# Filler matmuls on the tensor engine around the routing phase, and later issue of the expert-row scatter and loads

A Trainium2 kernel in raw Bass, reviewed for correctness before it was run.

## The reference

~~~python
import math
import jax, jax.numpy as jnp
from jax import lax
import numpy as np
D_MODEL = 1024
BATCH = 1
SEQ = 256
DEPTH = 2
DEC_BATCH = 8
DEC_SEQ = 1
PAST_LEN = 2048
PAGE_SIZE = 128
N_RET_LAYERS = (DEPTH + 1) // 2
N_HG_LAYERS = DEPTH // 2
RET_HEADS = 4
RET_DK = D_MODEL // RET_HEADS
RET_DV = 2 * D_MODEL // RET_HEADS
RET_QK = RET_HEADS * RET_DK
RET_V = RET_HEADS * RET_DV
HG_EXPAND = 128
HG_HEADS = D_MODEL // HG_EXPAND
HG_DK = HG_EXPAND
HG_DV = D_MODEL // HG_HEADS
HG_W = HG_HEADS * HG_DK
D_FF = 2816
N_EXPERTS = 8
TOP_K = 2
D_FF_EXPERT = 3584
CHUNK = 64
ROPE_THETA = 10000.0
NORM_EPS = 1e-6
GN_EPS = 1e-5
kernel_name = "retnet_hgrn2_hybrid_moe_step"
F32 = jnp.float32
def rmsnorm(x, g, eps=NORM_EPS):
    xf = x.astype(F32)
    y = xf * lax.rsqrt(jnp.mean(xf * xf, axis=-1, keepdims=True) + eps)
    return (y * g.astype(F32)).astype(x.dtype)
def rotary(x, pos):
    half = x.shape[-1] // 2
    inv = jnp.power(ROPE_THETA, -jnp.arange(half, dtype=F32) / half)
    ang = pos[:, None] * inv[None, :]
    cos = jnp.cos(ang)[None, :, None, :]
    sin = jnp.sin(ang)[None, :, None, :]
    x1, x2 = x[..., :half], x[..., half:]
    return jnp.concatenate([x1 * cos - x2 * sin, x2 * cos + x1 * sin], axis=-1)
def to_chunks(a, c):
    b, l = a.shape[0], a.shape[1]
    return jnp.moveaxis(a.reshape(b, l // c, c, *a.shape[2:]), 1, 0)
def from_chunks(a):
    a = jnp.moveaxis(a, 0, 1)
    return a.reshape(a.shape[0], a.shape[1] * a.shape[2], *a.shape[3:])
def retention_scan(q, k, v, s0):
    l, h = q.shape[1], q.shape[2]
    c = math.gcd(l, CHUNK)
    log_gamma = jnp.log1p(-jnp.exp2(-5.0 - jnp.arange(h, dtype=F32)))
    t = jnp.arange(c, dtype=F32)
    rel = t[:, None] - t[None, :]
    causal = rel >= 0
    decay_mask = jnp.where(causal[None], jnp.exp(jnp.where(causal, rel, 0.0)[None] * log_gamma[:, None, None]), 0.0)
    decay_in = jnp.exp((t + 1.0)[:, None] * log_gamma[None, :])
    decay_out = jnp.exp((c - 1.0 - t)[:, None] * log_gamma[None, :])
    decay_chunk = jnp.exp(c * log_gamma)
    def step(s, xs):
        qc, kc, vc = xs
        scores = jnp.einsum('bthd,bshd->bhts', qc, kc) * decay_mask[None]
        o = jnp.einsum('bhts,bshe->bthe', scores, vc) + jnp.einsum('bthd,bhde->bthe', qc * decay_in[None, :, :, None], s)
        s_new = s * decay_chunk[None, :, None, None] + jnp.einsum('bshd,bshe->bhde', kc * decay_out[None, :, :, None], vc)
        return s_new, o
    s_fin, o = lax.scan(step, s0, (to_chunks(q, c), to_chunks(k, c), to_chunks(v, c)))
    return from_chunks(o), s_fin
def hgrn_scan(q, k, logf, i, s0):
    l = q.shape[1]
    c = math.gcd(l, CHUNK)
    tri = jnp.tril(jnp.ones((c, c), dtype=bool))
    def step(s, xs):
        qc, kc, gc, ic = xs
        b = jnp.cumsum(gc, axis=1)
        diff = b[:, :, None] - b[:, None, :]
        w = jnp.exp(jnp.where(tri[None, :, :, None, None], diff, -jnp.inf))
        a = jnp.einsum('bthd,btshd->bhts', qc, w * kc[:, None])
        o = jnp.einsum('bhts,bshe->bthe', a, ic) + jnp.einsum('bthd,bhde->bthe', qc * jnp.exp(b), s)
        b_last = b[:, -1]
        s_new = s * jnp.exp(b_last)[..., None] + jnp.einsum('bshd,bshe->bhde', kc * jnp.exp(b_last[:, None] - b), ic)
        return s_new, o
    xs = (to_chunks(q, c), to_chunks(k, c), to_chunks(logf, c), to_chunks(i, c))
    s_fin, o = lax.scan(step, s0, xs)
    return from_chunks(o), s_fin
def retention_mixer(h, w_in, gn_g, w_out, s0, pos):
    bsz, l, _ = h.shape
    proj = h @ w_in
    q, k, v, g = jnp.split(proj, [RET_QK, 2 * RET_QK, 2 * RET_QK + RET_V], axis=-1)
    q = rotary(q.reshape(bsz, l, RET_HEADS, RET_DK).astype(F32), pos)
    k = rotary(k.reshape(bsz, l, RET_HEADS, RET_DK).astype(F32), pos) * (RET_DK ** -0.5)
    v = v.reshape(bsz, l, RET_HEADS, RET_DV).astype(F32)
    o, s = retention_scan(q, k, v, s0.astype(F32))
    mu = jnp.mean(o, axis=-1, keepdims=True)
    var = jnp.mean(jnp.square(o - mu), axis=-1, keepdims=True)
    on = (o - mu) * lax.rsqrt(var + GN_EPS) * gn_g.astype(F32).reshape(RET_HEADS, RET_DV)
    o = (jax.nn.silu(g.astype(F32)) * on.reshape(bsz, l, RET_V)).astype(h.dtype)
    return o @ w_out, s
def hgrn_mixer(h, w_in, lb, norm_g, w_out, s0):
    bsz, l, _ = h.shape
    proj = h @ w_in
    q, f, i, g = jnp.split(proj, 4, axis=-1)
    q = jax.nn.silu(q.astype(F32)).reshape(bsz, l, HG_HEADS, HG_DK)
    forget = lb[None, None, :] + (1.0 - lb[None, None, :]) * jax.nn.sigmoid(f.astype(F32))
    k = (1.0 - forget).reshape(bsz, l, HG_HEADS, HG_DK)
    logf = jnp.log(forget).reshape(bsz, l, HG_HEADS, HG_DK)
    i = i.astype(F32).reshape(bsz, l, HG_HEADS, HG_DV)
    o, s = hgrn_scan(q, k, logf, i, s0.astype(F32))
    on = o * lax.rsqrt(jnp.mean(o * o, axis=-1, keepdims=True) + NORM_EPS) * norm_g.astype(F32).reshape(HG_HEADS, HG_DV)
    o = (jax.nn.silu(g.astype(F32)) * on.reshape(bsz, l, HG_HEADS * HG_DV)).astype(h.dtype)
    return o @ w_out, s
def swiglu(h, wg, wu, wd):
    return (jax.nn.silu(h @ wg) * (h @ wu)) @ wd
def moe_swiglu(h, router, wg, wu, wd):
    probs = jax.nn.softmax((h @ router).astype(F32), axis=-1)
    vals, idx = lax.top_k(probs, TOP_K)
    vals = vals / jnp.sum(vals, axis=-1, keepdims=True)
    combine = jnp.sum(jax.nn.one_hot(idx, N_EXPERTS, dtype=F32) * vals[..., None], axis=-2)
    out = jnp.zeros(h.shape, F32)
    for e in range(N_EXPERTS):
        out = out + combine[..., e:e + 1] * swiglu(h, wg[e], wu[e], wd[e]).astype(F32)
    return out.astype(h.dtype)
def trunk(x, ret_states, hg_states, pos, state_dtype,
          norm_mix_g, norm_ffn_g, final_norm_g, ret_w_in, ret_gn_g, ret_w_out,
          hg_w_in, hg_lb_param, hg_norm_g, hg_w_out, ffn_w_gate, ffn_w_up, ffn_w_down,
          moe_router, moe_w_gate, moe_w_up, moe_w_down):
    p = jax.nn.softmax(hg_lb_param.astype(F32), axis=0)
    lbs = jnp.cumsum(p, axis=0) - p[0:1]
    new_ret, new_hg = [], []
    for layer in range(DEPTH):
        j = layer // 2
        h = rmsnorm(x, norm_mix_g[layer])
        if layer % 2 == 0:
            out, s = retention_mixer(h, ret_w_in[j], ret_gn_g[j], ret_w_out[j], ret_states[j], pos)
            new_ret.append(s.astype(state_dtype))
        else:
            out, s = hgrn_mixer(h, hg_w_in[j], lbs[layer], hg_norm_g[j], hg_w_out[j], hg_states[j])
            new_hg.append(s.astype(state_dtype))
        x = x + out
        h = rmsnorm(x, norm_ffn_g[layer])
        if layer % 2 == 0:
            x = x + swiglu(h, ffn_w_gate[j], ffn_w_up[j], ffn_w_down[j])
        else:
            x = x + moe_swiglu(h, moe_router[j], moe_w_gate[j], moe_w_up[j], moe_w_down[j])
    return rmsnorm(x, final_norm_g), jnp.stack(new_ret), jnp.stack(new_hg)
def setup_inputs(seed: int = 0) -> dict:
    key = jax.random.key(seed)
    ks = jax.random.split(key, 24)
    nrm = lambda k, shape, s: jax.random.normal(k, shape, F32) * s
    d = D_MODEL
    return {
        "x_prompt": nrm(ks[0], (BATCH, SEQ, d), 1.0),
        "x_sample": nrm(ks[1], (DEC_BATCH, DEC_SEQ, d), 1.0),
        "state_retention": nrm(ks[2], (N_RET_LAYERS, DEC_BATCH, RET_HEADS, RET_DK, RET_DV), 0.1),
        "state_hgrn": nrm(ks[3], (N_HG_LAYERS, DEC_BATCH, HG_HEADS, HG_DK, HG_DV), 0.5),
        "norm_mix_g": 1.0 + nrm(ks[4], (DEPTH, d), 0.02),
        "norm_ffn_g": 1.0 + nrm(ks[5], (DEPTH, d), 0.02),
        "final_norm_g": 1.0 + nrm(ks[6], (d,), 0.02),
        "ret_w_in": nrm(ks[7], (N_RET_LAYERS, d, 2 * RET_QK + 2 * RET_V), d ** -0.5),
        "ret_gn_g": 1.0 + nrm(ks[8], (N_RET_LAYERS, RET_V), 0.02),
        "ret_w_out": nrm(ks[9], (N_RET_LAYERS, RET_V, d), RET_V ** -0.5),
        "hg_w_in": nrm(ks[10], (N_HG_LAYERS, d, 4 * HG_W), d ** -0.5),
        "hg_lb_param": 1.0 + nrm(ks[11], (DEPTH, HG_W), 0.1),
        "hg_norm_g": 1.0 + nrm(ks[12], (N_HG_LAYERS, HG_HEADS * HG_DV), 0.02),
        "hg_w_out": nrm(ks[13], (N_HG_LAYERS, HG_HEADS * HG_DV, d), (HG_HEADS * HG_DV) ** -0.5),
        "ffn_w_gate": nrm(ks[14], (N_RET_LAYERS, d, D_FF), d ** -0.5),
        "ffn_w_up": nrm(ks[15], (N_RET_LAYERS, d, D_FF), d ** -0.5),
        "ffn_w_down": nrm(ks[16], (N_RET_LAYERS, D_FF, d), D_FF ** -0.5),
        "moe_router": nrm(ks[17], (N_HG_LAYERS, d, N_EXPERTS), d ** -0.5),
        "moe_w_gate": nrm(ks[18], (N_HG_LAYERS, N_EXPERTS, d, D_FF_EXPERT), d ** -0.5),
        "moe_w_up": nrm(ks[19], (N_HG_LAYERS, N_EXPERTS, d, D_FF_EXPERT), d ** -0.5),
        "moe_w_down": nrm(ks[20], (N_HG_LAYERS, N_EXPERTS, D_FF_EXPERT, d), D_FF_EXPERT ** -0.5),
    }
def reference(x_prompt, x_sample, state_retention, state_hgrn, norm_mix_g, norm_ffn_g, final_norm_g,
              ret_w_in, ret_gn_g, ret_w_out, hg_w_in, hg_lb_param, hg_norm_g, hg_w_out,
              ffn_w_gate, ffn_w_up, ffn_w_down, moe_router, moe_w_gate, moe_w_up, moe_w_down):
    weights = (norm_mix_g, norm_ffn_g, final_norm_g, ret_w_in, ret_gn_g, ret_w_out,
               hg_w_in, hg_lb_param, hg_norm_g, hg_w_out, ffn_w_gate, ffn_w_up, ffn_w_down,
               moe_router, moe_w_gate, moe_w_up, moe_w_down)
    bp, lp = x_prompt.shape[0], x_prompt.shape[1]
    ls = x_sample.shape[1]
    ret0 = jnp.zeros((N_RET_LAYERS, bp, RET_HEADS, RET_DK, RET_DV), F32)
    hg0 = jnp.zeros((N_HG_LAYERS, bp, HG_HEADS, HG_DK, HG_DV), F32)
    pos_p = jnp.arange(lp, dtype=F32)
    y_prompt, ret_p, hg_p = trunk(x_prompt, ret0, hg0, pos_p, x_prompt.dtype, *weights)
    pos_s = PAST_LEN + jnp.arange(ls, dtype=F32)
    y_sample, ret_s, hg_s = trunk(x_sample, state_retention, state_hgrn, pos_s, state_retention.dtype, *weights)
    return (y_prompt, y_sample, ret_p, ret_s, hg_p, hg_s)
_drawn_inputs = setup_inputs
def setup_inputs(seed=0):
    import zlib
    import numpy as np
    out = dict(_drawn_inputs(seed))
    spreads = {}
    factors = {}
    for name, (base, spread) in spreads.items():
        noise = np.random.default_rng([zlib.crc32(name.encode()), seed]).standard_normal(out[name].shape)
        drawn = base * np.exp(spread * noise) if base else spread * noise
        out[name] = __import__('jax').numpy.asarray(drawn.astype(out[name].dtype))
    for name, factor in factors.items():
        out[name] = (out[name] * factor).astype(out[name].dtype)
    return out
~~~

## The kernel before

This version passed the check below.

Parts that the change does not touch are left out, as marked.

~~~python
from contextlib import ExitStack
import numpy as np
import concourse.bass as bass
from concourse import mybir
ALU = mybir.AluOpType
ACT = mybir.ActivationFunctionType
F32 = mybir.dt.float32
F32R = mybir.dt.float32r
I32 = mybir.dt.int32
U32 = mybir.dt.uint32
AX = mybir.AxisListType
P = 128
D = 1024
KD = D // P
NP_ = 256
NS = 8
NT = NP_ + NS
PAST = 2048
RH, RDK, RDV = 4, 256, 512
HH = 8
FF = 2816
FT = FF // P
NE, FE = 8, 3584
C = 96
ROUNDS = -(-NT // C)
YROWS = -(-(ROUNDS * NE + 2) * C // P) * P
CHUNK = 64
NEPS, GEPS = 1e-6, 1e-5
PIECE = 4096
RING = 7
DRING = 3
N_SLOT = 3
HI_SLOT = 4
MOE_SLOT = (0, 3, 5, 6, 1, 2, 4, RING)
MRING = len(MOE_SLOT)
FPL = 4
UNITS = 6
TG = C // 32
HALF = FE // 2
GW = HALF // 4
HB = HALF // P
EXPERT = tuple((kind, h, z) for h in range(2) for kind in ("g", "u") for z in range(4)) + \
    tuple(("d", h, z) for h in range(2) for z in range(4))
EP = len(EXPERT)
GROUP_PIECES = 4
CONST = {}
_at = 0
for _n, _w in (("ident", P), ("mean_d", P), ("eps", 2),
               ("cos", NT), ("sin", NT), ("dmask", RH * 256), ("dout", 2 * RH), ("osel", NS), ("mean_gn", P), ("ones", P), ("col_gn", 64), ("col_hg", 64), ("rowsel", 8 * P),
               ("ltri", P), ("slot", C), ("exp8", 8), ("valid", 3), ("reset", NP_), ("lvl", 7 * P), ("place", 1)):
    CONST[_n] = (_at, _at + _w)
    _at += _w
NCONST = _at
FIRST = CONST["cos"][0]
def constants():
# ... lines 56 to 83 left out
    put("osel", sel)
    put("ident", np.eye(P, dtype=f))
    put("mean_d", np.full((P, P), 1.0 / D, f))
    put("mean_gn", np.full((P, P), 1.0 / RDV, f))
# ... lines 88 to 106 left out
GAMMA = [float(np.float32(1.0 - 2.0 ** (-5 - h))) for h in range(RH)]
GAIN = (0, 16, 8)
GAIN3 = 24
VEC = {"mix": 0, "ffn": 16, "gn": 32, "hgn": 48, "lb": 56}
NVEC = 72
QK_TILES = [[2 * h, 2 * h + 1, 8 + 2 * h, 9 + 2 * h] for h in range(RH)]
PAIRS = NS * RH // 2
PAIR_TILE = [8 + 12 * p // 5 for p in range(PAIRS)]
TURN_TILE = [PAIR_TILE[4 * h + 3] + 2 for h in range(RH)]
# ... lines 116 to 119 left out
HG_STEP = (0, 1, 2, 3, 5, 6, 8, 9, 10, 11)
HG_LEVEL = (None, 8, 7, 0, 1, 2, 3, 4, 5, 6)
HG_TILE = [("hi", i) for i in range(8)] + [("hg", i) for i in range(8)]
HUNITS = 3
def products_after(t):
    return [p for p in range(len(HG_STEP)) if HG_STEP[p] == t]
def fills():
# ... lines 127 to 187 left out
    for t in range(16):
# ... lines 189 to 200 left out
        if t == 13:
            for j in range(2):
                add((("hs", j), 2 + j))
            add((("hvar", 0), 4))
    for h in range(HH):
# ... lines 206 to 225 left out
def hybrid_step(nc, ins, outs):
    FILL, BANKS = fills()
    with ExitStack() as ctx:
        def sb(name, shape, dt=F32, scope=ctx):
            return scope.enter_context(nc.sbuf_tensor(name, shape, dt))
        def sem(name):
            return ctx.enter_context(nc.semaphore(name))
        cst = sb("cst", [P, NCONST])
        vec = sb("vec", [P, NVEC])
        lbt = sb("lbt", [P, 8, 8])
# ... lines 236 to 267 left out
        ps = ctx.enter_context(nc.psum_tensor("ps", [P, 8, 512], F32))
        def piece(s):
            return ring[:, s * PIECE:(s + 1) * PIECE]
        def cc(name):
            a, b = CONST[name]
            return cst[:, a:b]
        ident, ones = cc("ident"), cc("ones")
        cos, sin = cc("cos"), cc("sin")
        dmask = cc("dmask").rearrange("p (h t) -> p h t", h=RH)
# ... lines 277 to 356 left out
        first_rows = part(earena, 6432, TG, 256)
        y_out = part(cst, CONST["ones"][0], TG, 512)
        g_row = cst[:, CONST["lvl"][0] - 128:CONST["lvl"][1]]
        frees_at = 9264
        gfin = cst[:, CONST["dmask"][0]:CONST["dmask"][1]]
        x_row = cst[:, CONST["lvl"][0] - 128:CONST["lvl"][0] + 640].rearrange("p (t n) -> p t n", t=TG)
        xe = part(xe_mem, 0, KD, C)
        g_group = part(hide_mem, 384, 1, 256)
        hide = [part(hide_mem, h * HB * C, HB, C) for h in range(2)]
        squares_at = [h_tok[:, 0, :], xe_mem[:, 0:D], hide_mem[:, 0:D]]
        RB = frees_at
# ... lines 368 to 409 left out
        y_scr = nc.dram_tensor("y_scr", (YROWS, D), F32)
# ... lines 411 to 477 left out
        x_row_in = sem("expert_x_rows_in")
        xe_ok = sem("expert_x_ready")
        gate_ok = sem("expert_silu_ready")
        mult_ok = sem("expert_hidden_multiplied")
# ... lines 482 to 501 left out
        def bank(name, parts=P):
            return ps[0:parts, FILL[name][0], :]
        def filled(eng, name):
            b, k = FILL[name]
# ... lines 506 to 534 left out
        HG_ORDER = (1, 0, 2, 3)
# ... lines 536 to 541 left out
        NDENSE = len(dense)
        LAST_READ = {0: ("hg", 7), 1: ("hw", 3), 2: ("hw", 7), N_SLOT: ("hg", 7), HI_SLOT: ("hw", 7)}
# ... lines 544 to 574 left out
        NB = len(blocks)
        DEPTH = {"wo": 16, "fd": FT}
        LAST_BLOCK = {}
# ... lines 578 to 580 left out
            if block_closes(n):
                filled(eng, blocks[n][0])
            else:
                eng.wait_ge(fw_used, sum(not block_closes(m) for m in range(n + 1)))
        def blocks_of(name):
            return [n for n in range(NB) if blocks[n][0] == name]
        def block_view(memory, n):
            _, _, off, w, nk, col, k0, k1, _ = blocks[n]
            v = memory[:, off:off + nk * w].rearrange("p (k n) -> p k n", k=nk)
            return v[:, k0:k1, col:col + P]
        def block_raw(n):
            return block_view(piece(where[blocks[n][1]]), n)
        def block_lo(n):
            return block_view(ring_lo[where[blocks[n][1]]], n)
        def block_hi(n):
            k = blocks[n][7] - blocks[n][6]
            return fw_hi[:, n % FPL, 0:P * k].rearrange("p (k n) -> p k n", k=k)
        def block_closes(n):
            return blocks[n][7] + blocks[n][8] == DEPTH.get(blocks[n][0][0], KD)
        moe_g = ins["moe_w_gate"][0].rearrange("e (p k) n -> p e k n", p=P)
        moe_u = ins["moe_w_up"][0].rearrange("e (p k) n -> p e k n", p=P)
        def moe_piece(t):
            s = MOE_SLOT[t % MRING]
            return last_slot[:, :] if s == RING else piece(s)
        def moe_blocks(kind, z):
            return 2 if kind != "d" else min(4, HB - 4 * z)
        def moe_source(e, kind, h, z):
            if kind == "d":
                rows = ins["moe_w_down"][0][bass.ds(e, 1), HALF * h:HALF * h + HALF, :]
                return rows.rearrange("e (p j) n -> p e (j n)", p=P)[:, :, PIECE * z:PIECE * z + D * moe_blocks(kind, z)]
            w = moe_g if kind == "g" else moe_u
            return w[:, bass.ds(e, 1), 2 * z:2 * z + 2, HALF * h:HALF * h + HALF]
        def moe_dest(kind, t, z):
            if kind == "d":
                return moe_piece(t)[:, 0:D * moe_blocks(kind, z)].rearrange("p (e n) -> p e n", e=1)
            return moe_piece(t)[:, 0:2 * HALF].rearrange("p (e k n) -> p e k n", e=1, k=2)
        def moe_bank(e, group):
            return 3 * ((e + group) % 2)
        X_AT = 9
        POS_BANK = 6
        last_bank = (0, 6, 2)
        ret_in = ins["state_retention"][0].rearrange("b h (k p) e -> b h p k e", p=P)
        ret_out = outs["ret_s"][0].rearrange("b h (k p) e -> b h p k e", p=P)
        ret_pout = outs["ret_p"][0, 0].rearrange("h (k p) e -> h p k e", p=P)
        hg_in = ins["state_hgrn"][0].rearrange("b h d e -> h d b e")
        hg_out = outs["hg_s"][0].rearrange("b h d e -> h d b e")
        hg_pout = outs["hg_p"][0, 0].rearrange("h d e -> d h e")
        block = ctx.enter_context(nc.Block())
        def unit_of(u):
            return u % NS, u // NS
        @block.sync
        def _(sp):
            sp.wait_ge(s_x, 32)
            for n, (name, loads) in enumerate(dense):
                if n >= DRING:
                    consumed(sp, LAST_BLOCK[dense[n - DRING][0]])
                for j, (src, k, w) in enumerate(loads):
                    dst = piece(n % DRING)[:, j * k * w:(j + 1) * k * w].rearrange("p (k n) -> p k n", k=k)
                    sp.dma_start(dst, src).then_inc(first_arrived if n + j == 0 else arrived[n % DRING], 16)
                a, b = CONST["dmask"][0], NCONST
                if n == 0:
                    sp.dma_start(cst[:, FIRST:a], ins["consts"][:, FIRST:a]).then_inc(s_rot, 16)
                if n == 2:
                    sp.dma_start(cst[:, a:b], ins["consts"][:, a:b]).then_inc(s_c2, 16)
            def reused(e, t):
                prev = t - MRING
                if prev < 0:
                    e, prev = e - 1, prev + EP
                sp.wait_ge(w_used, e * EP + (prev + 2))
            def load_piece(e, t):
                kind, h, z = EXPERT[t]
                sp.dma_start(moe_dest(kind, t, z), moe_source(e, kind, h, z)).then_inc(moe_arrived[t % MRING], 16)
            def load_rows(i):
                rows = y_scr[bass.ds(i * C, C), :].rearrange("(t s) n -> s t n", t=TG)
                for c in range(4):
                    sp.dma_start(x_row[32 * c:32 * c + 32], rows[:, :, 256 * c:256 * c + 256]).then_inc(x_row_in, 16)
            for t in range(EP):
                if t == X_AT:
                    sp.wait_ge(x_scattered, 96)
                    load_rows(2)
# ... lines 661 to 663 left out
                elif t < MRING and MOE_SLOT[t] == HI_SLOT + 2:
                    filled(sp, ("hs", 1))
                    for j in range(2):
                        sp.wait_ge(hu_out[j], 16 * len(range(j, HH, HUNITS)))
# ... lines 668 to 676 left out
            def expert(e, i):
                for t in range(EP):
                    if t == X_AT:
                        sp.wait_ge(xe_ok, i + 1)
                        load_rows(i + 2)
                    reused(i, t)
# ... lines 683 to 704 left out
        def _(pool):
            nc.gpsimd.memset(ring[:, spare:spare + 1024], 0.0).then_inc(pad_zero, 1)
            def load_state(u):
                b, h = unit_of(u)
                j = u % UNITS
                if u >= UNITS:
                    pool.wait_ge(unit_out[j], 16 * (u // UNITS))
                pool.dma_start(unit[:, j, :].rearrange("p (k e) -> p k e", k=2), ret_in[b, h])\
                    .then_inc(unit_s[j], 16)
            pool.wait_ge(arrived[0], need[dense[0][0]])
            for u in range(UNITS):
                load_state(u)
            for p_ in range(PAIRS):
                for u in (2 * p_, 2 * p_ + 1):
                    b, h = unit_of(u)
                    freed(pool, ("vb", u))
                    pool.dma_start(ret_out[b, h], unit[:, u % UNITS, :].rearrange("p (k e) -> p k e", k=2))\
                        .then_inc(unit_out[u % UNITS], 16)
                for u in (2 * p_ + 4, 2 * p_ + 5):
                    if UNITS <= u < NS * RH:
                        load_state(u)
            for h in range(UNITS):
                pool.wait_ge(unit_out[h], 16 * len(range(h, NS * RH, UNITS)))
            pool.wait_ge(s_store, 16 * RH)
            filled(pool, ("sot", RH - 1))
            nc.gpsimd.memset(zeros, 0.0).then_inc(zero_ok, 1)
            pool.wait_ge(zero_ok, 1)
            nz = YROWS // P
            pool.dma_start(y_scr[:, :].rearrange("(t p) d -> p t d", p=P),
                           zeros.to_broadcast([P, nz, D])).then_inc(zero_stored, 16)
            def load_h(h):
                if h >= HUNITS:
                    pool.wait_ge(hu_out[h % HUNITS], 16 * (h // HUNITS))
                    filled(pool, ("itr", h - HUNITS + 1))
                pool.dma_start(hunit[h % HUNITS], hg_in[h]).then_inc(hu_in[h % HUNITS], 16)
            for h in range(HUNITS):
                load_h(h)
            for h in range(HH):
                freed(pool, ("ib", 1, h))
                pool.dma_start(hg_out[h], hunit[h % HUNITS]).then_inc(hu_out[h % HUNITS], 16)
                if h and h - 1 + HUNITS < HH:
                    load_h(h - 1 + HUNITS)
            pool.dma_start(w_rt, ins["moe_router"][0].rearrange("(k p) e -> p k e", p=P)).then_inc(rt_in, 16)
            pool.dma_start(gfin, ins["final_norm_g"].partition_broadcast(P)).then_inc(rows_in, 16)
            freed(pool, ("lv", 4, 3))
            pool.dma_start(g_row, ins["norm_ffn_g"][1].partition_broadcast(P)).then_inc(rows_in, 16)
            filled(pool, ("hvar", 0))
            for c in range(4):
                pool.dma_start(g_group[32 * c:32 * c + 32, 0, :],
                               ins["norm_ffn_g"][1][256 * c:256 * c + 256].partition_broadcast(32)).then_inc(rows_in, 16)
            pool.wait_ge(h_tok_ok, 3)
            pool.wait_ge(rows_ok, 1)
            for t in range(3):
                m = P if t < 2 else NS
                for w in range(2):
                    pool.indirect_dma_start(y_scr[:, :], bass.IndirectOffsetOnAxis(ap=rowi[0:m, w, t:t + 1], axis=0),
                                            h_tok[0:m, t, :], None).then_inc(x_scattered, 16)
            pool.wait_ge(w_seen, 32)
            for t in range(3):
                m = P if t < 2 else NS
                for w, dst in enumerate((ya, yb)):
                    pool.indirect_dma_start(dst[0:m, t, :], None, y_scr[:, :],
                                            bass.IndirectOffsetOnAxis(ap=rowi[0:m, w, t:t + 1], axis=0))\
                        .then_inc(ya_in[t], 16)
        @block.scalar
        def _(act):
            A = nc.scalar
            steps = [0]
            def link(i):
                steps[0] += 1
                i.then_inc(act_step, 1)
                act.wait_ge(act_step, steps[0])
            act.dma_start(x_in[:, 0:2, :], ins["x_prompt"][0].rearrange("(t p) d -> p t d", p=P)).then_inc(s_x, 16)
            act.dma_start(x_in[0:NS, 2, :], ins["x_sample"].rearrange("b s d -> (b s) d")).then_inc(s_x, 16)
            act.dma_start(cst[:, 0:FIRST], ins["consts"][:, 0:FIRST]).then_inc(s_c, 16)
            for src, r, n in ((ins["norm_mix_g"].rearrange("l (k p) -> (l k) p", p=P), VEC["mix"], 16),
                              (ins["norm_ffn_g"].rearrange("l (k p) -> (l k) p", p=P), VEC["ffn"], 16),
                              (ins["ret_gn_g"].rearrange("l (k p) -> (l k) p", p=P), VEC["gn"], 16),
                              (ins["hg_norm_g"].rearrange("l (k p) -> (l k) p", p=P), VEC["hgn"], 8),
                              (ins["hg_lb_param"].rearrange("l (k p) -> (l k) p", p=P), VEC["lb"], 16)):
                act.dma_start(vrow[r:r + n, :], src).then_inc(s_v, 16)
            def gain_high(n, hi, k):
                A.activation(hi[:, k, :], xT[:, k, :], ACT.Copy, scale=vec[:, GAIN[n] + k:GAIN[n] + k + 1])\
                    .then_inc(h_hi_ok, 1)
            def square(n, c):
                A.activation(sq_at[n][:, 2 * c:2 * c + 2, :], xT[:, 2 * c:2 * c + 2, :], ACT.Square).then_inc(squares, 1)
            def root(n):
                filled(act, ("ms", n))
                frees(A.activation(std[:, :], bank(("ms", n))[:, 0:NT], ACT.Sqrt, bias=eps_n), ("ms", n))
            def high_part(n):
                if blocks[n][1] == ("rwq", 0) and blocks[n][2] == 0:
# ... lines 796 to 819 left out
            for t in range(8 * RH + 16):
# ... lines 821 to 857 left out
                for p_ in pairs_after(t):
# ... lines 859 to 866 left out
                    for u in (2 * p_, 2 * p_ + 1):
                        S = unit[:, u % UNITS, :]
# ... lines 869 to 941 left out
            for t in range(16):
# ... lines 943 to 960 left out
                if t < HH:
                    act.wait_ge(hu_in[t % HUNITS], 16 * (t // HUNITS + 1))
                    for b in range(NS):
                        S = hunit[t % HUNITS][:, b, :]
# ... lines 965 to 980 left out
                if t == 13:
                    for j in range(2):
                        filled(act, ("hs", j))
                        frees(A.copy(hs_out[:, 4 * j:4 * j + 4, :], bank(("hs", j)).rearrange("p (a t) -> p a t", a=4)),
                              ("hs", j))
                    freed(act, ("hs", 0))
                    freed(act, ("hs", 1))
                    act.dma_start(hg_pout, hs_out).then_inc(hs_store, 16)
            filled(act, ("hvar", 0))
# ... lines 990 to 1023 left out
            with act.Fori(0, rounds) as r:
                for e in range(NE):
# ... lines 1026 to 1029 left out
                    for q in range(2):
                        A.copy(y_out[64 * q:64 * q + 32], ps[64 * q + 32:64 * q + 64, b:b + TG, :]).then_inc(y_half_ok, 1)
                    act.wait_ge(y_ok, i * 2 + 2)
                    rows = y_scr[bass.ds(i * C, C), :].rearrange("(t s) n -> s t n", t=TG)
                    for q in range(2):
                        act.dma_start(rows[:, :, 512 * q:512 * q + 512], y_out[64 * q:64 * q + 32]).then_inc(y_store, 16)
                    for h in range(2):
                        act.wait_ge(w_used, i * EP + (2 * GROUP_PIECES * h + GROUP_PIECES + 1))
                        act.wait_ge(turn_ok, i * 2 + (h + 1))
                        b = moe_bank(e, 2 * h)
                        A.activation(act_g, ps[:, b:b + TG, 0:GW], ACT.Silu).then_inc(gate_ok, 1)
            A.activation(red3[:, 0:1], eps_n, ACT.Sqrt)
            act.wait_ge(w_used, rounds * (NE * EP) + 1)
            for t in range(TG):
                A.copy(y_hi[:, t, :], ps[:, moe_bank(NE - 1, 4) + t, :]).then_inc(last_hi_ok, 1)
            for t in range(3):
                m = P if t < 2 else NS
# ... lines 1047 to 1059 left out
        def _(dve):
            V = nc.vector
# ... lines 1062 to 1136 left out
            def update(u):
# ... lines 1138 to 1141 left out
                for k in range(2):
                    S = unit[:, j, 512 * k:512 * k + 512]
# ... lines 1144 to 1302 left out
            T = [bch[:, :, c, CHUNK - 1] for c in range(4)]
# ... lines 1304 to 1311 left out
            def exponents(p):
# ... lines 1313 to 1315 left out
                L = lev[p % 2]
# ... lines 1317 to 1341 left out
            def operands(p):
                l = HG_LEVEL[p]
                dve.wait_ge(lev_exp, p)
                L = lev[p % 2]
# ... lines 1346 to 1352 left out
                else:
                    L = L.rearrange("p (h t) -> p h t", h=8)
                    i = V.tensor_tensor(L, L, hk[:, :, 0:NP_], ALU.mult)
                i.then_inc(lev_x, 1)
            def choose(l):
                if l:
                    freed(dve, ("lv", l - 1, 3))
                for j in range(4):
# ... lines 1361 to 1363 left out
                    if l == 0:
                        i = V.tensor_tensor(dst, src, ident.unsqueeze(1).to_broadcast([P, 4, P]), ALU.mult)
                    else:
                        i = V.copy_predicated(dst, lvl[:, l - 1, :].unsqueeze(1).to_broadcast([P, 4, P]), src)
                    frees(i, ("lv", l, j))
            def update_head(h):
                S = hunit[h % HUNITS]
# ... lines 1371 to 1511 left out
            def turn_rows(rows):
                V.transpose(xe.rearrange("p k (t s) -> p t k s", t=TG), rows.rearrange("p t (f b) -> p t b f", b=KD))\
                    .then_inc(xe_ok, 1)
            turn_rows(first_rows)
            V.tensor_copy(row_g, rowi)
# ... lines 1517 to 1531 left out
            with dve.Fori(0, rounds) as r:
                for e in range(NE):
                    i = r * NE + e
                    b = moe_bank(e - 1, 4)
                    for q in range(2):
                        z = slice(64 * q, 64 * q + 32)
                        dve.wait_ge(y_half_ok, i * 2 + (q + 1))
                        V.tensor_tensor(y_out[z], ps[z, b:b + TG, :], y_out[z], ALU.add).then_inc(y_ok, 1)
                    for h in range(2):
                        b = moe_bank(e, 2 * h + 1)
                        dve.wait_ge(gate_ok, i * 2 + (h + 1))
                        dve.wait_ge(w_used, i * EP + (2 * GROUP_PIECES * (h + 1) + 1))
                        V.tensor_tensor(act_g, act_g, ps[:, b:b + TG, 0:GW], ALU.mult).then_inc(mult_ok, 1)
                        dve.wait_ge(mult_ok, i * 2 + (h + 2))
                        V.transpose(hide[h].rearrange("p k (t s) -> p t k s", t=TG),
# ... lines 1547 to 1549 left out
                    if e == 0:
                        dve.wait_ge(last_pos_full, r + 1)
                        for t in range(TG):
                            V.tensor_scalar(last_sel[:, t, :], ps[:, POS_BANK, 0:NT], 32.0 * t, cc("place"),
                                            ALU.subtract, ALU.is_equal).then_inc(last_sel_ok, 1)
            def early(t):
# ... lines 1556 to 1560 left out
            def late(t):
                m = P if t < 2 else NS
                dve.wait_ge(last_full, t + 1)
                V.scalar_tensor_tensor(out=yf[0:m, t, :].rearrange("p (a n) -> p a n", a=2),
                                       in0=ps[0:m, last_bank[t]:last_bank[t] + 2, :], scalar=w_slot[0:m, t:t + 1],
                                       in1=yf[0:m, t, :].rearrange("p (a n) -> p a n", a=2),
                                       op0=ALU.mult, op1=ALU.add).then_inc(fin_in, 1)
# ... lines 1568 to 1575 left out
            for t in range(TG):
                dve.wait_ge(last_hi_ok, t + 1)
                V.tensor_tensor(y_lo[:, t, :], ps[:, moe_bank(NE - 1, 4) + t, :], y_hi[:, t, :].bitcast(F32), ALU.subtract)\
                    .then_inc(last_lo_ok, 1)
            late(0)
# ... lines 1581 to 1586 left out
        def _(pe):
# ... lines 1588 to 1597 left out
            def turn_x(j):
                claim(("xt", j))
                for a in range(4):
                    k = 4 * (j % 2) + a
                    i = nc.tensor.transpose(bank(("xt", j))[:, P * a:P * a + P], x_in[:, j // 2, P * k:P * k + P], ident)
                close(i, ("xt", j))
            turn_x(0)
            turn_x(2)
            for k in range(KD):
                i = nc.tensor.transpose(bank(("xt", 4))[:, NS * k:NS * k + NS], x_in[0:NS, 2, P * k:P * k + P],
                                        ident[0:NS, 0:NS])
            close(i, ("xt", 4))
            pe.wait_ge(s_v, 80)
            close(nc.tensor.transpose(bank(("xt", 5))[:, 0:NVEC], vrow[0:NVEC, :], ident[0:NVEC, 0:NVEC]), ("xt", 5))
            turn_x(1)
            turn_x(3)
# ... lines 1614 to 1644 left out
            def to_tokens(kind, src, dst, samples=True):
# ... lines 1646 to 1648 left out
                for a in range(2):
                    i = nc.tensor.transpose(o[:, P * a:P * a + P], kind[:, P * a:P * a + P], ident)
                if samples:
                    i = nc.tensor.transpose(o[0:NS, 256:384], kind[:, NP_:NT], ident)
                close(i, dst)
            def scores(h):
# ... lines 1655 to 1662 left out
            def k_rows(h):
                claim(("kdt", h))
                for st in range(2):
                    for k in range(2):
                        i = nc.tensor.transpose(bank(("kdt", h))[:, 256 * st + P * k:256 * st + P * k + P],
                                                kT[:, 2 * h + k, P * st:P * st + P], ident)
                close(i, ("kdt", h))
            def attend(h, j):
# ... lines 1671 to 1696 left out
            def sample_pair(p_):
# ... lines 1698 to 1701 left out
                for c in range(2):
                    u = 2 * p_ + c
                    pe.wait_ge(unit_s[u % UNITS], 16 * (u // UNITS + 1))
                    for k in range(2):
                        a, z = 128 * (2 * k + c) + 31 * r, 32 * (2 * c + k)
                        q = q_pad[:, h % 2, :, :].rearrange("p a b -> p (a b)")[:, a:a + 32]
                        i = mm(ps[z:z + 32, FILL[("orow", h)][0], :], q, unit[:, u % UNITS, 512 * k:512 * k + 512],
                               r == 0, r == 3)
                if r == 3:
# ... lines 1711 to 1714 left out
                for c in range(2):
                    u = 2 * p_ + c
                    claim(("vb", u))
                    for e in range(4):
                        col = v_smp[:, 4 * h + e, 2 * r + c:2 * r + c + 1].to_broadcast([P, P])
                        i = nc.tensor.transpose(bank(("vb", u))[:, P * e:P * e + P], col, ident)
                    close(i, ("vb", u))
            def sample_turn(h):
# ... lines 1723 to 1794 left out
            def rows_of_i(t):
# ... lines 1796 to 1800 left out
                if t <= 8:
                    for a in range(2):
                        i = nc.tensor.transpose(o[:, P * a:P * a + P], itmp[:, h % 2, P * a:P * a + P], ident)
                if h:
                    freed(pe, ("ib", 1, h - 1))
# ... lines 1806 to 1808 left out
            def spread_i(h):
                for z in range(2):
                    claim(("ib", z, h))
                    for a in range(4):
                        col = itmp[:, h % 2, NP_ + 4 * z + a:NP_ + 4 * z + a + 1].to_broadcast([P, P])
                        i = nc.tensor.transpose(bank(("ib", z, h))[:, P * a:P * a + P], col, ident)
                    close(i, ("ib", z, h))
            def attention_product(p):
# ... lines 1817 to 1821 left out
                L = lev[p % 2].rearrange("p (h t) -> p h t", h=8)
                if p == 1:
                    L = lev[1].rearrange("p (n t) -> p n t", t=P)
                    for j in range(4):
                        claim(("kt", j))
                        for a in range(4):
                            i = nc.tensor.transpose(bank(("kt", j))[:, P * a:P * a + P], L[:, 4 * j + a, :], ident)
                        close(i, ("kt", j))
                elif p == 2:
# ... lines 1831 to 1848 left out
            def state_product():
                for j in range(4):
                    freed(pe, ("kt", j))
                for j in range(2):
                    claim(("hs", j))
                    for a in range(4):
                        h = 4 * j + a
                        for st in range(2):
                            i = mm(bank(("hs", j))[:, P * a:P * a + P], kd_tok[:, 2 * h + st, :],
                                   i_tok[:, st, P * h:P * h + P], st == 0, st == 1)
                    close(i, ("hs", j))
            def head_outputs():
                freed(pe, ("itr", 6))
# ... lines 1862 to 1877 left out
                claim(("hvar", 0))
                for h in range(HH):
                    pe.wait_ge(sq_ok, RH + 1 + h // 4)
                    i = mm(bank(("hvar", 0), 8)[:, 0:NT], col_hg[:, h, :], osq[:, h, :], h == 0, h == 7)
                close(i, ("hvar", 0))
            for t in range(16):
                project(HG_TILE[t])
                if 1 <= t <= 9:
                    rows_of_i(t)
                if 1 <= t <= 8:
                    spread_i(t - 1)
                for p in products_after(t):
                    attention_product(p)
                if t == 12:
                    head_outputs()
                if t == 13:
                    state_product()
                    head_squares()
            pe.wait_ge(r8_ok, 2)
            for h in range(HH):
                claim(("hrs", h))
                close(mm(bank(("hrs", h))[:, 0:NT], rowsel[0:8, h, :], rstd8), ("hrs", h))
            def finished(k):
                freed(pe, ("hw", k))
                if not k:
                    pe.wait_ge(rt_ok, 1)
                    claim(("lg", 0))
                i = mm(bank(("lg", 0), 32)[:, 0:NT], w_pad[:, k, :], xT[:, k, :], k == 0, k == 7)
                if k == 7:
                    close(i, ("lg", 0))
                for t in range(3):
                    m = P if t < 2 else NS
                    name = ("tok", t, k // 4)
                    if k % 4 == 0:
                        claim(name)
                    i = nc.tensor.transpose(bank(name)[0:m, P * (k % 4):P * (k % 4) + P], xT[:, k, P * t:P * t + m], ident)
                    if k % 4 == 3:
                        close(i, name)
            for i in range(8):
                for n in blocks_of(("hw", i)):
                    product(n, oH_hi, oH_lo, (lambda k: pe.wait_ge(o_ok, RH + k + 1)) if i == 0 else None)
                if i:
                    finished(i - 1)
            finished(7)
            freed(pe, ("lg", 0))
            claim(("lgt", 0))
            for t in range(3):
                m = P if t < 2 else NS
                i = nc.tensor.transpose(bank(("lgt", 0), m)[:, 8 * t:8 * t + 8], lg_row[:, P * t:P * t + m], ident[0:8, 0:8])
            close(i, ("lgt", 0))
            pe.wait_ge(mask_ok, 1)
            claim(("rk", 0))
            for t in range(4):
                for s in range(min(t + 1, 3)):
                    m = P if s < 2 else NS
                    i = mm(bank(("rk", 0))[:, 8 * t:8 * t + 8], (cc("ltri") if s == t else ones)[0:m, :], mm_[0:m, s, :],
                           s == 0, s == min(t, 2))
            close(i, ("rk", 0))
            for t in range(3):
                freed(pe, ("tok", t, 1))
            for name in ("lgt", "rk"):
                freed(pe, (name, 0))
            pe.sem_inc(w_used, 1)
            pe.wait_ge(sel_ok, 1)
            for t in range(TG):
                q = t // 2
                if t % 2 == 0:
                    claim(("first", q))
                for s in range(3):
                    m = P if s < 2 else NS
                    for c in range(4):
                        j = mm(bank(("first", q))[32 * c:32 * c + 32, 256 * (t % 2):256 * (t % 2) + 256],
                               gsel[0:m, s, 32 * t:32 * t + 32], x_tok[0:m, s, 256 * c:256 * c + 256], s == 0, s == 2)
                if t in (1, 2):
                    close(j, ("first", q))
            pe.wait_ge(route_ok, 1)
            rounds = pe.value_load(nri[0:1, 0:1], min_val=1, max_val=ROUNDS)
            pe.wait_ge(last_ok, 1)
            last = pe.value_load(last_visit[0:1, 0:1], min_val=NE - 1, max_val=ROUNDS * NE - 1)
            with pe.Fori(0, rounds) as r:
                for e in range(NE):
                    n = r * NE + e
                    def rows_times(t, kind, h, z):
                        b = moe_bank(e, 2 * h + (kind == "u"))
                        for k in range(2 * z, 2 * z + 2):
                            w = moe_piece(t)[:, HALF * (k % 2):HALF * (k % 2) + HALF]
                            for g in range(TG):
                                for c in range(4):
                                    i = mm(ps[32 * c:32 * c + 32, b + g, 0:GW], xe[:, k, 32 * g:32 * g + 32],
                                           w[:, GW * c:GW * c + GW], k == 0, k == KD - 1)
                        return i
                    def hidden_times(t, h, z):
                        b = moe_bank(e, 4)
                        for k in range(4 * z, 4 * z + moe_blocks("d", z), 2):
                            for g in range(TG):
                                for c in range(4):
                                    a = k + c % 2
                                    w = moe_piece(t)[:, D * (a % 4) + 512 * (c // 2):D * (a % 4) + 512 * (c // 2) + 512]
                                    i = mm(ps[32 * c:32 * c + 32, b + g, :], hide[h][:, a, 32 * g:32 * g + 32], w,
                                           h == 0 and k == 0, h == 1 and k == HB - 2)
                        return i
                    for t, (kind, h, z) in enumerate(EXPERT):
                        if z == 0:
                            if (kind, h) == ("g", 0):
                                pe.wait_ge(xe_ok, n + 1)
                                pe.wait_ge(mult_ok, n * 2 + 1)
                            elif (kind, h) == ("u", 0):
                                pe.wait_ge(y_ok, n * 2 + 2)
                            elif (kind, h) == ("g", 1):
                                pe.wait_ge(gate_ok, n * 2 + 1)
                            elif (kind, h) == ("u", 1):
                                pe.wait_ge(mult_ok, n * 2 + 2)
                            else:
                                pe.wait_ge(gate_ok, n * 2 + 2)
# ... lines 1992 to 1995 left out
                        if e == 0 and t == 2 * GROUP_PIECES - 1:
                            pe.wait_ge(last_pos_ok, 1)
                            pe.wait_ge(last_sel_ok, r * TG + 1)
                            for s in range(3):
                                m = P if s < 2 else NS
                                i = mm(ps[:, POS_BANK, P * s:P * s + m], pos_wide[0:m, s, :], ident[0:m, 0:m])
                            i.then_inc(last_pos_full, 1)
            pe.wait_ge(mult_ok, last * 2 + 3)
            mm(ps[0:32, last_bank[2], 0:1], ident[:, 0:32], ident[:, 0:1])
            pe.wait_ge(last_sel_ok, rounds * TG + 1)
            mm(ps[0:32, last_bank[2], 0:1], ident[:, 0:32], ident[:, 0:1])
            for s in range(3):
                m = P if s < 2 else NS
                for y, y_part_ok in ((y_hi, last_hi_ok), (y_lo, last_lo_ok)):
                    for t in range(TG):
                        pe.wait_ge(y_part_ok, t + 1)
                        for q in range(2):
                            z = slice(64 * q, 64 * q + 64)
                            i = mm(ps[0:m, last_bank[s] + q, :], last_sel[z, t, P * s:P * s + m], y[z, t, :],
                                   y is y_hi and t == 0, y is y_lo and t == TG - 1)
                i.then_inc(last_full, 1)
INPUTS = ["x_prompt", "x_sample", "state_retention", "state_hgrn", "norm_mix_g", "norm_ffn_g", "final_norm_g",
          "ret_w_in", "ret_gn_g", "ret_w_out", "hg_w_in", "hg_lb_param", "hg_norm_g", "hg_w_out", "ffn_w_gate",
          "ffn_w_up", "ffn_w_down", "moe_router", "moe_w_gate", "moe_w_up", "moe_w_down"]
OUTPUTS = [("y_p", (1, NP_, D)), ("y_s", (NS, 1, D)), ("ret_p", (1, 1, RH, RDK, RDV)),
           ("ret_s", (1, NS, RH, RDK, RDV)), ("hg_p", (1, 1, HH, P, P)), ("hg_s", (1, NS, HH, P, P))]
def kernel(**inputs):
# ... lines 2023 to 2027 left out
    ins = {n: nc.dram_tensor("in_" + n, a.shape, mybir.dt.from_np(a.dtype), kind="ExternalInput").ap()
           for n, a in arrays.items()}
    outs = {n: nc.dram_tensor("out_" + n, s, F32, kind="ExternalOutput").ap() for n, s in OUTPUTS}
# ... lines 2031 to 2034 left out
~~~

## The change

The change keeps the tensor engine active while the vector engine ranks tokens and builds the routing tables, so that the expert products start on a warm clock. A helper multiplies the identity by resident constants into a PSUM bank that has no fill of its own in this phase, and the results are discarded. The scatter of normalised tokens to DRAM now waits until the first expert's rows are transposed, and the next visit's rows are requested at piece 12 instead of piece 9. Both moves keep DMA traffic away from the weight pieces needed first.

~~~diff
--- before.py
+++ after.py
@@ -615,10 +615,11 @@
                 return moe_piece(t)[:, 0:D * moe_blocks(kind, z)].rearrange("p (e n) -> p e n", e=1)
             return moe_piece(t)[:, 0:2 * HALF].rearrange("p (e k n) -> p e k n", e=1, k=2)
         def moe_bank(e, group):
             return 3 * ((e + group) % 2)
-        X_AT = 9
+        X_AT = 12
         POS_BANK = 6
+        IDLE_BANK = 3
         last_bank = (0, 6, 2)
         ret_in = ins["state_retention"][0].rearrange("b h (k p) e -> b h p k e", p=P)
         ret_out = outs["ret_s"][0].rearrange("b h (k p) e -> b h p k e", p=P)
         ret_pout = outs["ret_p"][0, 0].rearrange("h (k p) e -> h p k e", p=P)
@@ -753,8 +754,9 @@
                 pool.dma_start(g_group[32 * c:32 * c + 32, 0, :],
                                ins["norm_ffn_g"][1][256 * c:256 * c + 256].partition_broadcast(32)).then_inc(rows_in, 16)
             pool.wait_ge(h_tok_ok, 3)
             pool.wait_ge(rows_ok, 1)
+            pool.wait_ge(xe_ok, 1)
             for t in range(3):
                 m = P if t < 2 else NS
                 for w in range(2):
                     pool.indirect_dma_start(y_scr[:, :], bass.IndirectOffsetOnAxis(ap=rowi[0:m, w, t:t + 1], axis=0),
@@ -1912,8 +1914,12 @@
                         claim(name)
                     i = nc.tensor.transpose(bank(name)[0:m, P * (k % 4):P * (k % 4) + P], xT[:, k, P * t:P * t + m], ident)
                     if k % 4 == 3:
                         close(i, name)
+            def keep_busy(*columns):
+                freed(pe, ("hs", 1))
+                for n in columns:
+                    mm(ps[:, IDLE_BANK, 0:n], ident, cst[:, 0:n])
             for i in range(8):
                 for n in blocks_of(("hw", i)):
                     product(n, oH_hi, oH_lo, (lambda k: pe.wait_ge(o_ok, RH + k + 1)) if i == 0 else None)
                 if i:
@@ -1924,8 +1930,9 @@
             for t in range(3):
                 m = P if t < 2 else NS
                 i = nc.tensor.transpose(bank(("lgt", 0), m)[:, 8 * t:8 * t + 8], lg_row[:, P * t:P * t + m], ident[0:8, 0:8])
             close(i, ("lgt", 0))
+            keep_busy(512, 512)
             pe.wait_ge(mask_ok, 1)
             claim(("rk", 0))
             for t in range(4):
                 for s in range(min(t + 1, 3)):
@@ -1937,8 +1944,9 @@
                 freed(pe, ("tok", t, 1))
             for name in ("lgt", "rk"):
                 freed(pe, (name, 0))
             pe.sem_inc(w_used, 1)
+            keep_busy(512, 384)
             pe.wait_ge(sel_ok, 1)
             for t in range(TG):
                 q = t // 2
                 if t % 2 == 0:
@@ -1949,8 +1957,9 @@
                         j = mm(bank(("first", q))[32 * c:32 * c + 32, 256 * (t % 2):256 * (t % 2) + 256],
                                gsel[0:m, s, 32 * t:32 * t + 32], x_tok[0:m, s, 256 * c:256 * c + 256], s == 0, s == 2)
                 if t in (1, 2):
                     close(j, ("first", q))
+            keep_busy(512, 512, 384)
             pe.wait_ge(route_ok, 1)
             rounds = pe.value_load(nri[0:1, 0:1], min_val=1, max_val=ROUNDS)
             pe.wait_ge(last_ok, 1)
             last = pe.value_load(last_visit[0:1, 0:1], min_val=NE - 1, max_val=ROUNDS * NE - 1)
~~~

## The check

The check is the build for the chip, then a run in the instruction-level simulator with its race detector on. The run must end, and the outputs must be finite and agree with the reference within bounds. The ways it can end:

A. it passes
B. a data race: two accesses to the same memory (SBUF, PSUM or DRAM) that nothing orders, a PSUM bank conflict among them
C. a semaphore race: a wait that different increments can meet, or an increment or clear that is not ordered with a wait and can change what the wait sees
D. deadlock or hang: instructions wait on each other for ever, whether the build finds the cycle, the simulator stops, or the run times out
E. NaN or inf turns up in an output or on the way
F. wrong values: finite, but they differ from the reference by more than the check allows
G. a read of memory that was never written or still holds another tile's data, or an access out of bounds
H. the build refuses the kernel: no space, an operand or instruction that the hardware rules do not allow, or a check of the builder such as low-precision accumulation
I. the chip stops the program with an error

## The review, before the run

**Row prefetch, `X_AT = 12`.** There are EP = 24 pieces and MRING = 8.
- Piece 11 needs `w_used >= i*24 + 5`. None of the waits shown before `load_rows` at piece 12 needs that visit's row turn.
- `xe_ok >= i + 1` means the earlier `x_row` has been consumed, so the new load does not overwrite live rows.
- Each load still gives 4 × 16 increments, in the same order.
- Block i+2 is read while visit i stores block i, so they are disjoint. No fault found.

**Scatter delay, `pool.wait_ge(xe_ok, 1)`.**
- Only `turn_rows` on the vector engine raises `xe_ok`, and the first increment comes from `turn_rows(first_rows)`.
- That chain is `sel_ok`, the `first` products, then DVE. Nothing visible in it waits on `x_scattered`.
- SP stops for `x_scattered` only at piece 12. Pieces 0 to 11 are issued earlier, and PE can start on them. No cycle found.
- `g_row` overlaps `x_row`, but the load still follows the scatter, which follows `h_tok_ok`.

**Filler operands.**
- `cst[:, 0:n]` with n ≤ 512 spans `ident` (0–128), `mean_d` (128–256), `eps` (256–258) and part of `cos` (258–522). All are DMA-loaded and finite.
- PE did not visibly read `cos` before. It is ordered through the rotary work that already waits for `s_rot`.
- The output is 512 fp32 columns, exactly one bank. `mm` with default flags is used elsewhere.

**Filler destination, bank 3.**
- `("hs", 1)` was added at bank `2 + 1 = 3`. `freed(pe, ("hs", 1))` protects the ScalarE copy of the HGRN state. Later fills in the elided table cannot be seen, but the helper treats this as the last one.
- Named fills are not the only users of bank 3. The expert loop stores the previous visit's result at the start of each visit, including visit 0, where there is none.
- DVE uses `b = moe_bank(e - 1, 4)`. For e = 0 this is `3 * ((-1 + 4) % 2) = 3`, so visit 0 reads banks 3, 4 and 5.
- ScalarE's `A.copy(y_out[...], ps[64 * q + 32:64 * q + 64, b:b + TG, :])` takes partitions 32–63 and 96–127. DVE takes 0–31 and 64–95. Together they touch every quadrant that the filler writes.

**What orders that read after the fillers.**
- ScalarE's wait is elided. The protocol implies `w_used >= i*EP + 1`: the final copy waits for `rounds * (NE * EP) + 1`, and each piece adds one.
- At i = 0 that is 1, supplied by `pe.sem_inc(w_used, 1)`. That increment follows the `freed` waits on `tok`, `lgt` and `rk`, so it used to mean PE had finished with these banks.
- Two filler groups now come after it: `keep_busy(512, 384)` and `keep_busy(512, 512, 384)`.
- The first of these may be ordered through the later `first` fill and DVE. The last comes after `close(j, ("first", q))` and carries no increment. PE's next signal is a piece completion inside the loop, which raises `w_used` to 2.
- `route_ok` goes from the routing producer to PE, so it does not show that PE drained the fillers. ScalarE can take the round count and read bank 3 while PE is still writing it.
- PE's `pe.wait_ge(y_ok, n * 2 + 2)` guards only the `u` product, which is later. It does not hold back the fillers.
- The data is finite and lands in dummy block 0, so values would survive. The access itself is unordered. The Trainium skill's "PSUM — Partial Sum Buffer" says two engines in one bank and quadrant collide.

The first group, before `rk`, is covered by the `rk` completion and its `freed` wait.

**Least trusted place:** the last `keep_busy` against visit 0's read of banks 3–5. It would be safe only if ScalarE's elided wait required at least one finished piece.

Chances: A 24%, B 64%, C 3%, D 3%, E 1%, F 2%, G 2%, H 1%, I 0%.

Forecast: B

## The result

The version failed with a data race.

~~~text
PsumBankConflict: PSUM bank conflict (core 0): Activation READ(ps) and the earlier PE WRITE(ps) both use PSUM bank 3, partitions 32-63, and nothing orders them: the earlier instruction is PE instruction #4893 and engine Activation is only synchronized with PE instructions through #4891. Two engines may not access one 2048-byte PSUM bank within the same 32-partition quadrant at the same time, reads included and whether or not their bytes overlap (here partitions 0-127 on PE and 32-63 on Activation): the bank is one single-ported RAM per partition and the hardware does not arbitrate. On trn2 the NEFF runs to completion and NRT reports TRAINIUM_NC_ERROR_TYPE_PSUM_COLLISION (NRT_EXEC_COMPLETED_WITH_ERR, code 1004), a colliding read can return corrupted data and a colliding Activation or DVE write is mostly dropped; measured for every pairing of a PE write, an Activation read or write and a DVE read or write in one block, clean across quadrants and across banks. Order the two with a semaphore wait, or put them on different banks. (neuron-cc's scheduler fences such pairs, in a pass concourse does not run; Tile serializes the accesses to each PSUM bank.)
Prior Instruction I-10309 :  PE Matmult out=[dt.float32@ps_set+1536:[[4096, 128], [1, 384]]] in=[dt.float32@cst_set:[[4622, 128], [1, 384]], dt.float32@cst_set:[[4622, 128], [1, 128]]] start_tensor_calc=True stop_tensor_calc=True tile_size=(128, 128) tile_position=(0, 0) 
Current Instruction I-2067 : ACT TensorCopy wait:S[expert_y_stored]>=R[Activation_tmp_2064] out=[dt.float32@cst_set+1954:[[4622, 32], [1, 1536]]] in=[dt.float32@ps_set+132608:[[4096, 32], [1, 1536]]]  update:S[expert_y_half_copied]++1
~~~

## The repair

A later version passed the same check. Against the failing version:

~~~diff
--- before.py
+++ after.py
@@ -612,19 +612,19 @@
             return w[:, bass.ds(e, 1), 2 * z:2 * z + 2, HALF * h:HALF * h + HALF]
         def moe_dest(kind, t, z):
             if kind == "d":
                 return moe_piece(t)[:, 0:D * moe_blocks(kind, z)].rearrange("p (e n) -> p e n", e=1)
             return moe_piece(t)[:, 0:2 * HALF].rearrange("p (e k n) -> p e k n", e=1, k=2)
         def moe_bank(e, group):
             return 3 * ((e + group) % 2)
         X_AT = 12
         POS_BANK = 6
-        IDLE_BANK = 3
+        IDLE_BANK = 2
         last_bank = (0, 6, 2)
         ret_in = ins["state_retention"][0].rearrange("b h (k p) e -> b h p k e", p=P)
         ret_out = outs["ret_s"][0].rearrange("b h (k p) e -> b h p k e", p=P)
         ret_pout = outs["ret_p"][0, 0].rearrange("h (k p) e -> h p k e", p=P)
         hg_in = ins["state_hgrn"][0].rearrange("b h d e -> h d b e")
         hg_out = outs["hg_s"][0].rearrange("b h d e -> h d b e")
         hg_pout = outs["hg_p"][0, 0].rearrange("h d e -> d h e")
         block = ctx.enter_context(nc.Block())
         def unit_of(u):
@@ -1910,19 +1910,19 @@
                 for t in range(3):
                     m = P if t < 2 else NS
                     name = ("tok", t, k // 4)
                     if k % 4 == 0:
                         claim(name)
                     i = nc.tensor.transpose(bank(name)[0:m, P * (k % 4):P * (k % 4) + P], xT[:, k, P * t:P * t + m], ident)
                     if k % 4 == 3:
                         close(i, name)
             def keep_busy(*columns):
-                freed(pe, ("hs", 1))
+                freed(pe, ("hw", 5))
                 for n in columns:
                     mm(ps[:, IDLE_BANK, 0:n], ident, cst[:, 0:n])
             for i in range(8):
                 for n in blocks_of(("hw", i)):
                     product(n, oH_hi, oH_lo, (lambda k: pe.wait_ge(o_ok, RH + k + 1)) if i == 0 else None)
                 if i:
                     finished(i - 1)
             finished(7)
             freed(pe, ("lg", 0))
~~~

## Which parts matter

Each of these was run through the same check:

- only the part of the repair at lines 621 to 621 (from `IDLE_BANK = 3`) of the failing version: passed the check
- only the part of the repair at lines 1919 to 1919 (from `freed(pe, ("hs", 1))`) of the failing version: failed with a data race, as before

## Why

In two of its three calls, `keep_busy` writes PSUM bank 3 from the tensor engine after that bank has already been handed to the expert loop.

**The other user of bank 3.** At the start of each visit the loop stores the previous visit's result, and visit 0 does so too. `moe_bank(e - 1, 4)` with e = 0 is `3 * ((-1 + 4) % 2)` = 3. With TG = 3, ScalarE and then VectorE read banks 3 to 5.

The message shows this read. Its input offset is 132608 = 32 × 4096 + 3 × 512, which is partition 32, bank 3, and it covers 1536 columns. That is `ps[64 * q + 32:64 * q + 64, b:b + TG, :]` with q = 0. Bank 3 occurs there only for even e. From e = 2 on, earlier waits on finished pieces already order ScalarE after the fillers, so this is visit 0.

**The order.** `pe.sem_inc(w_used, 1)` follows the `freed` waits on `tok`, `lgt` and `rk`, and gives the value 1. No piece has finished by then. ScalarE's wait for visit 0 is left out, but the `i * EP` counting implies that it asks for 1.

In the version before the change, the only PE writes between that increment and the loop are the `first` products, whose banks the left-out fill table sets; that version passed. The change puts `keep_busy(512, 384)` directly after the increment, and `keep_busy(512, 512, 384)` after the `first` products. Neither carries an increment. PE's own `pe.wait_ge(y_ok, n * 2 + 2)` comes later in code order and cannot hold them back.

**Which filler was reported.** The reported write has 384 columns at element 1536 of `ps`, so it is the last matmul of one of these two groups. ScalarE was ordered through PE instruction #4891 and the write is #4893. A gap of two fits the increment or its predecessor at #4891, then 512 columns, then 384. This points to `keep_busy(512, 384)`, if each matmul counts as one instruction.

The numbering rule is not printed, nor whether waits and increments are counted, so this is likely, not certain. By the same reading the last group is unordered too, but only one finding is printed.

**The repair.** `IDLE_BANK = 2` removes the fault, and on its own it passed. Bank 2 belongs to visit 0's gate group: `moe_bank(0, 0)` = 0, so banks 0 to 2. The next reader of bank 2 visible in the loop is ScalarE's Silu. It first waits for `w_used` of at least `2 * GROUP_PIECES * h + GROUP_PIECES + 1`, which is 5 for visit 0, h = 0.

Those four extra increments come from gate pieces that PE issues after every filler. The first gate product also starts with `k == 0`, so the filler's leftover is overwritten in the columns `0:GW` that the Silu reads. This is a real ordering, so the fault is cured and not merely hidden from the check.

The edit from `freed(pe, ("hs", 1))` to `freed(pe, ("hw", 5))` alone failed as before. A wait for an earlier user of the bank cannot order a later reader. With bank 2 it adds no protection here either: `finished(k)` already runs `freed(pe, ("hw", k))` for every k before the first filler. It only makes the helper name the fill that presumably held bank 2 last; the fill table is left out.

`X_AT = 12` and `pool.wait_ge(xe_ok, 1)` are in both the failing and the passing version, so they are not enough to cause this failure, and neither is a PE or ScalarE access to PSUM.

## On a chip

Yes, if the two accesses overlap in time. The Trainium skill's "PSUM — Partial Sum Buffer" says that a PE write and a ScalarE read in one bank and quadrant at once raise `PSUM_COLLISION`, end the run with status 1004 and can return wrong data. Visit 0's data appears to land in a dummy block, which is read from the code, so the status is the more certain harm; whether the two really overlap in time on a chip is not shown.

## The review in hindsight

The review was right about the letter, the bank and the reader. The deciding step was computing `moe_bank(e - 1, 4)` for e = 0, seeing that visit 0 reads banks 3 to 5 although there is no previous result, and noting that two filler groups follow `pe.sem_inc(w_used, 1)`.

Its doubtful point is which group it trusted least. "The first of these may be ordered through the later `first` fill and DVE" let it set `keep_busy(512, 384)` aside and call the last group the least trusted place. That chain runs from PE to DVE. Nothing shown makes ScalarE, the engine that reads first, wait on it, though ScalarE's lines just before the loop are left out. The only order that the printed code suggests for ScalarE is the increment, so both groups had to be treated as open, and the instruction numbers seem to point to the earlier one.

## What to carry to other kernels

When work is added after a semaphore increment, ask what that increment used to promise and whether the new work breaks the promise. For scratch writes to a PSUM bank, check the next reader as well as the last user; a wait for the bank to be freed covers only the past. Evaluate bank formulas at the first trip, where a pipelined loop may read a previous result that does not exist. For discarded results, look for a bank whose next reader waits on the completion of later work of the writing engine, and check as well its earlier readers, any accumulation group open in it, and that what the next reader reads is overwritten first.
